# Hybrid pooling and stick-breaking trunk: earlier gate groups, layer-0 output products started inside the pooling phase, a third preloaded block for the last product, and a two-part final norm

A Trainium2 kernel in Tile, reviewed for correctness before it was run.

## The reference

~~~python
import math
import jax, jax.numpy as jnp
from jax import lax
import numpy as np
D_MODEL = 1024
BATCH = 1
SEQ = 1024
DEPTH = 2
N_MIXERS = 2
EXPAND = 2
D_INNER = EXPAND * D_MODEL
POOL_WINDOWS = (2, 4, 8, 16)
N_POOL_GROUPS = len(POOL_WINDOWS)
POOL_GROUP_DIM = D_INNER // N_POOL_GROUPS
SB_HEADS = 16
SB_QK_DIM = 64
SB_V_DIM = D_INNER // SB_HEADS
SB_QK_WIDTH = SB_HEADS * SB_QK_DIM
Q_BLOCK = 128
RMS_EPS = 1e-6
N_POOL_LAYERS = (DEPTH + 1) // 2
N_SB_LAYERS = DEPTH // 2
kernel_name = "hybrid_pool_stickbreaking_trunk"
def rms_norm(x, g):
    x32 = x.astype(jnp.float32)
    inv = lax.rsqrt(jnp.mean(x32 * x32, axis=-1, keepdims=True) + RMS_EPS)
    return (x32 * inv * g.astype(jnp.float32)).astype(x.dtype)
def causal_pool_minus_self(u, window):
    S = u.shape[1]
    u32 = u.astype(jnp.float32)
    c = jnp.cumsum(u32, axis=1)
    c_shift = jnp.pad(c, ((0, 0), (window, 0), (0, 0)))[:, :S]
    count = jnp.minimum(jnp.arange(S) + 1, window).astype(jnp.float32)
    mean = (c - c_shift) / count[None, :, None]
    return (mean - u32).astype(u.dtype)
def pooling_mixer(u, w_in, w_group, scale, w_out):
    B, S, _ = u.shape
    proj = u @ w_in
    xb, z = jnp.split(proj, 2, axis=-1)
    xg = xb.reshape(B, S, N_POOL_GROUPS, POOL_GROUP_DIM)
    pooled = jnp.stack(
        [causal_pool_minus_self(xg[:, :, gi], w) for gi, w in enumerate(POOL_WINDOWS)],
        axis=2)
    mixed = jnp.einsum('bsgi,gio->bsgo', pooled, w_group).reshape(B, S, D_INNER)
    y = mixed * scale * jax.nn.silu(z)
    return y @ w_out
def stick_breaking_attention(q, k, v):
    S = q.shape[2]
    scale = 1.0 / math.sqrt(q.shape[-1])
    n_blocks = S // Q_BLOCK
    outs = []
    for bi in range(n_blocks):
        q_lo = bi * Q_BLOCK
        k_len = q_lo + Q_BLOCK
        qb = q[:, :, q_lo:q_lo + Q_BLOCK].astype(jnp.float32)
        kb = k[:, :, :k_len].astype(jnp.float32)
        vb = v[:, :, :k_len].astype(jnp.float32)
        z = jnp.einsum('bhqd,bhkd->bhqk', qb, kb) * scale
        q_pos = q_lo + jnp.arange(Q_BLOCK)
        k_pos = jnp.arange(k_len)
        mask = k_pos[None, :] < q_pos[:, None]
        log_beta = jax.nn.log_sigmoid(z)
        log_om = jnp.where(mask, jax.nn.log_sigmoid(-z), 0.0)
        later = lax.cumsum(log_om, axis=3, reverse=True) - log_om
        a = jnp.where(mask, jnp.exp(log_beta + later), 0.0)
        outs.append(jnp.einsum('bhqk,bhkd->bhqd', a, vb))
    return jnp.concatenate(outs, axis=2).astype(v.dtype)
def stick_breaking_mixer(u, w_in, w_out):
    B, S, _ = u.shape
    proj = u @ w_in
    q, k, v, z = jnp.split(
        proj, [SB_QK_WIDTH, 2 * SB_QK_WIDTH, 2 * SB_QK_WIDTH + D_INNER], axis=-1)
    q = q.reshape(B, S, SB_HEADS, SB_QK_DIM).transpose(0, 2, 1, 3)
    k = k.reshape(B, S, SB_HEADS, SB_QK_DIM).transpose(0, 2, 1, 3)
    v = v.reshape(B, S, SB_HEADS, SB_V_DIM).transpose(0, 2, 1, 3)
    o = stick_breaking_attention(q, k, v)
    o = o.transpose(0, 2, 1, 3).reshape(B, S, D_INNER)
    y = o * jax.nn.silu(z)
    return y @ w_out
def setup_inputs(seed: int = 0) -> dict:
    key = jax.random.key(seed)
    ks = jax.random.split(key, 10)
    f32 = jnp.float32
    x = jax.random.normal(ks[0], (BATCH, SEQ, D_MODEL), f32)
    norm_g = 1.0 + 0.02 * jax.random.normal(ks[1], (DEPTH, D_MODEL), f32)
    pool_w_in = jax.random.normal(ks[2], (N_POOL_LAYERS, D_MODEL, 2 * D_INNER), f32) * D_MODEL ** -0.5
    pool_w = jax.random.normal(ks[3], (N_POOL_LAYERS, N_POOL_GROUPS, POOL_GROUP_DIM, POOL_GROUP_DIM), f32) * POOL_GROUP_DIM ** -0.5
    pool_scale = 1.0 + 0.02 * jax.random.normal(ks[4], (N_POOL_LAYERS, D_INNER), f32)
    pool_w_out = jax.random.normal(ks[5], (N_POOL_LAYERS, D_INNER, D_MODEL), f32) * D_INNER ** -0.5
    sb_w_in = jax.random.normal(ks[6], (N_SB_LAYERS, D_MODEL, 2 * SB_QK_WIDTH + 2 * D_INNER), f32) * D_MODEL ** -0.5
    sb_w_out = jax.random.normal(ks[7], (N_SB_LAYERS, D_INNER, D_MODEL), f32) * D_INNER ** -0.5
    norm_f = 1.0 + 0.02 * jax.random.normal(ks[8], (D_MODEL,), f32)
    return {"x": x, "norm_g": norm_g, "pool_w_in": pool_w_in, "pool_w": pool_w,
            "pool_scale": pool_scale, "pool_w_out": pool_w_out, "sb_w_in": sb_w_in,
            "sb_w_out": sb_w_out, "norm_f": norm_f}
def reference(x, norm_g, pool_w_in, pool_w, pool_scale, pool_w_out, sb_w_in, sb_w_out, norm_f):
    h = x
    for i in range(DEPTH):
        u = rms_norm(h, norm_g[i])
        j = i // N_MIXERS
        if i % N_MIXERS == 0:
            h = h + pooling_mixer(u, pool_w_in[j], pool_w[j], pool_scale[j], pool_w_out[j])
        else:
            h = h + stick_breaking_mixer(u, sb_w_in[j], sb_w_out[j])
    return rms_norm(h, norm_f)
_drawn_inputs = setup_inputs
def setup_inputs(seed=0):
    import zlib
    import numpy as np
    out = dict(_drawn_inputs(seed))
    spreads = {}
    factors = {'norm_g': 3.125, 'pool_scale': 5.804, 'norm_f': 2.996}
    for name, (base, spread) in spreads.items():
        noise = np.random.default_rng([zlib.crc32(name.encode()), seed]).standard_normal(out[name].shape)
        drawn = base * np.exp(spread * noise) if base else spread * noise
        out[name] = __import__('jax').numpy.asarray(drawn.astype(out[name].dtype))
    for name, factor in factors.items():
        out[name] = (out[name] * factor).astype(out[name].dtype)
    return out
~~~

## The kernel before

This version passed the check below.

~~~python
import math
from contextlib import ExitStack
import concourse.bass as bass
import concourse.tile as tile
from concourse import mybir
from concourse.masks import make_identity
from concourse._compat import with_exitstack
F32 = mybir.dt.float32
F32R = mybir.dt.float32r
AF = mybir.ActivationFunctionType
ALU = mybir.AluOpType
PSUM = bass.MemoryType.PSUM
P = 128
S = 1024
D = 1024
DI = 2048
NT = S // P
NK = D // P
NH = 16
DK = 64
WINDOWS = (2, 4, 8, 16)
EPS = 1e-6
ZSCALE = 1.0 / math.sqrt(DK)
@with_exitstack
def trunk(ctx, tc, x, xt, g, pw, pg, psc, pwo, sqk, sv, sz, swo, nf, out):
    nc = tc.nc
    act = nc.scalar.activation
    const = ctx.enter_context(tc.tile_pool(name="const", bufs=1))
    small = ctx.enter_context(tc.tile_pool(name="small", bufs=4))
    wspl = ctx.enter_context(tc.tile_pool(name="wspl", bufs=5))
    dram = ctx.enter_context(tc.tile_pool(name="dram", bufs=1, space=bass.MemoryType.DRAM))
    g_sb = const.tile([P, 2 * NK], F32, name="g_sb")
    nc.scalar.dma_start(g_sb, g)
    warm = const.tile([P, 1], F32, name="warm")
    nc.vector.memset(warm, 0.0)
    act(warm, warm, AF.Silu)
    sc_sb = const.tile([P, DI // P], F32, name="sc_sb")
    ident = const.tile([P, P], F32, name="ident")
    make_identity(nc, ident)
    mhalf = const.tile([P, 1], F32, name="mhalf")
    nc.gpsimd.memset(mhalf, -0.5)
    but_first = const.tile([P, 1], F32, name="but_first")
    nc.gpsimd.memset(but_first, 1.0)
    nc.gpsimd.affine_select(
        out=but_first, in_=but_first, pattern=[[0, 1]], base=P - 1, channel_multiplier=-1,
        compare_op=ALU.is_gt, fill=0.0)
    ratio = {}
    for w in WINDOWS:
        r = const.tile([P, w - 1], F32, name=f"ratio{w}")
        for j in range(w - 1):
            nc.gpsimd.memset(r[:, j:j + 1], w / (w - 1 - j))
        ratio[w] = r
    yd = {n: dram.tile([8, P, 512], F32, name=f"y{n}_dram") for n in range(8)}
    yd1 = {n: dram.tile([8, P, 512], F32, name=f"y{n}_dram1") for n in range(8)}
    wd1 = {n: dram.tile([8, P, 512], F32, name=f"w{n}_dram1") for n in (3, 5, 6, 7)}
    def mm3(ps, lh, ll, rh, rl, start, stop, more=False):
        nc.tensor.matmul(ps, lhsT=lh, rhs=rh, start=start, stop=False, skip_group_check=more)
        nc.tensor.matmul(ps, lhsT=lh, rhs=rl, start=False, stop=False, skip_group_check=more)
        nc.tensor.matmul(ps, lhsT=ll, rhs=rh, start=False, stop=stop, skip_group_check=more)
    def split(raw, pool=None, name="w"):
        pool = pool or wspl
        hi = pool.tile([P, 512], F32R, name=f"{name}_hi")
        lo = pool.tile([P, 512], F32R, name=f"{name}_lo")
        act(hi, raw, AF.Copy)
        nc.vector.tensor_tensor(lo, raw, hi, ALU.subtract)
        return hi, lo
    def raw_of(src, pool, name="w_raw", queue=nc.sync, **kw):
        raw = pool.tile([P, 512], F32, name=name, **kw)
        queue.dma_start(raw, src)
        return raw
    def rstd_of(parts):
        n = len(parts)
        ssq = small.tile([P, 2], F32, name="ssq")
        for i, part in enumerate(parts):
            junk = small.tile([P, 512], mybir.dt.bfloat16, name="junk", bufs=1)
            act(junk, part, AF.Square, accum_out=ssq[:, i:i + 1])
        if n == 2:
            nc.gpsimd.tensor_tensor(ssq[:, 0:1], ssq[:, 0:1], ssq[:, 1:2], ALU.add)
        ms = small.tile([P, 1], F32, name="ms")
        nc.gpsimd.tensor_scalar(ms, ssq[:, 0:1], 1.0 / D, EPS, ALU.mult, ALU.add)
        rs = small.tile([P, 1], F32, name="rs")
        nc.gpsimd.tensor_tensor(rs, ms, mhalf, ALU.pow)
        return rs
    xv = x.rearrange("(t p) c -> t p c", p=P)
    HALVES = (1, 0)
    def out_product(ps, operands, more=False, kbs=range(8)):
        for kb in kbs:
            (wh, wl), (yh, yl) = operands(kb)
            for t in range(4):
                ts_ = slice(t * P, (t + 1) * P)
                mm3(ps[t], yh[:, ts_], yl[:, ts_], wh, wl, kb == 0 and not more, kb == 7, more)
    ps_ctx = ExitStack()
    banks = ps_ctx.enter_context(tc.tile_pool(name="banks", bufs=8, space=PSUM))
    def bank():
        return banks.tile([P, 512], F32, name="bk")
    with tc.tile_pool(name="l0", bufs=2) as l0:
        B = {}
        G = {n: [None] * 4 for n in range(1, 8)}
        def u_tile(n, kb):
            t = tuple(l0.tile([P, 512], F32R, name=f"g{n}_{kb}{x_}", bufs=1) for x_ in "hl")
            G[n][kb] = t
            return t
        def pl_tile(dtype=F32):
            return l0.tile([P, 512], dtype, name="pl", bufs=16)
        def wide(i):
            return l0.tile([P, S + 16], F32, name="xb" if i % 2 else "wsum")
        def split_to(t, raw, scale=None):
            hi, lo = t
            if scale is None:
                act(hi, raw, AF.Copy)
                nc.vector.tensor_tensor(lo, raw, hi, ALU.subtract)
            else:
                act(hi, raw, AF.Copy, scale=scale)
                nc.vector.scalar_tensor_tensor(lo, in0=raw, scalar=scale, in1=hi, op0=ALU.mult, op1=ALU.subtract)
        def t0_tile():
            return l0.tile([P, S], F32, name="t0")
        def load_xt(k, l, n):
            j, kb = divmod(k, 4)
            t = B[j, l, kb] = pl_tile()
            nc.sync.dma_start(t, xt[k * P:(k + 1) * P, HALVES[l] * 512:HALVES[l] * 512 + 512])
            split_to(u_tile(n, kb), t, g_sb[:, k:k + 1])
        rsb = {}
        rss = {}
        def factors(l):
            ssq = small.tile([P, 4], F32, name="ssq4")
            for j in range(4):
                if l == 0 or j == 3:
                    t = wide(j)[:, :D]
                else:
                    t = l0.tile([P, S + 16], F32, name="old", bufs=1)[:, :D] if j == 0 else t0_tile()
                nc.sync.dma_start(t, xv[4 * HALVES[l] + j])
                act(t, t, AF.Square, accum_out=ssq[:, j:j + 1])
            rs = rss[l] = small.tile([P, 4], F32, name="rs4")
            nc.gpsimd.tensor_scalar(rs, ssq, 1.0 / D, EPS, ALU.mult, ALU.add)
            nc.gpsimd.tensor_tensor(rs, rs, mhalf.broadcast_to([P, 4]), ALU.pow)
        def spread(l):
            pt = bank()
            for j in range(4):
                nc.tensor.transpose(pt[:, j * P:(j + 1) * P], rss[l][:, j:j + 1].broadcast_to([P, P]), ident)
            rsb[l] = l0.tile([P, 512], F32, name="w_raw" if l else "rsb", bufs=3 if l else 1)
            act(rsb[l], pt, AF.Copy)
        def to_u(k, l):
            j, kb = divmod(k, 4)
            t = B[j, l, kb]
            nc.vector.scalar_tensor_tensor(
                t, in0=t, scalar=g_sb[:, k:k + 1], in1=rsb[l], op0=ALU.mult, op1=ALU.mult)
        def u_split(n, kb, raw):
            split_to(u_tile(n, kb), raw)
        def product(ps, w, n, more=False):
            for kb in range(4):
                ks = slice(kb * P, (kb + 1) * P)
                mm3(ps, w[0][:, ks], w[1][:, ks], *G[n][kb], kb == 0 and not more, kb == 3, more)
        def tmp():
            return l0.tile([P, 512], F32, name="avx", bufs=4)
        def scaled(d, ps, l, fn):
            d = d[:, HALVES[l] * 512:HALVES[l] * 512 + 512]
            nc.vector.tensor_tensor(d, ps, rsb[l], ALU.mult)
            if fn != AF.Copy:
                act(d, d, fn)
        def sums(a11, a21, a22):
            s1 = l0.tile([P, 512], F32, name="w_raw", bufs=3)
            nc.gpsimd.tensor_tensor(s1, a21, a22, ALU.add)
            nc.gpsimd.tensor_tensor(a21, a21, a11, ALU.add)
            nc.gpsimd.tensor_tensor(a11, a11, s1, ALU.add)
            return s1
        class Group:
            def __init__(self, c):
                self.c, self.a = c, {}
            def load(self, i, j):
                self.a[i, j] = raw_of(pw[self.c + i][:, j * 512:j * 512 + 512], l0, "a_raw", bufs=6)
            def rest(self, dst, fn):
                self.load(0, 0)
                p1 = bank()
                product(p1, split(self.a[0, 0]), 1)
                v = tmp()
                nc.vector.tensor_tensor(v, p1, rsb[0], ALU.mult)
                self.load(1, 0)
                self.load(1, 1)
                a11, a21, a22 = self.a[0, 0], self.a[1, 0], self.a[1, 1]
                s1 = sums(a11, a21, a22)
                add = nc.gpsimd.tensor_tensor
                def out(i, l, in0, in1):
                    half = HALVES[l]
                    d = dst[i][:, half * 512:half * 512 + 512]
                    nc.vector.tensor_tensor(d, in0, in1, ALU.subtract)
                    if fn != AF.Copy:
                        act(d, d, fn)
                p6, p7, p5 = bank(), bank(), bank()
                product(p6, split(a11), 6)
                nc.vector.tensor_tensor(v, p6, v, ALU.subtract)
                product(p7, split(a21), 7)
                x_ = tmp()
                nc.vector.tensor_tensor(x_, v, p7, ALU.subtract)
                product(p5, split(s1), 5)
                out(1, 1, x_, p5)
                self.load(0, 1)
                product(p1, split(self.a[0, 1]), 2, True)
                scaled(dst[0], p1, 0, fn)
                a12 = self.a[0, 1]
                add(a12, a12, a11, ALU.add)
                product(p7, split(a22), 4, True)
                out(1, 0, v, p7)
                product(p5, split(a12), 3, True)
                out(0, 1, p5, v)
        def xb_tile(name="xb", bufs=2):
            t = l0.tile([P, S + 16], F32, name=name, bufs=bufs)
            nc.gpsimd.memset(t[:, S:], 0.0)
            return t
        def pool_block(gi, c, xb, pooled):
            w = WINDOWS[gi]
            cur, d = xb, 1
            while d < w:
                nxt = l0.tile([P, S + 16], F32, name="wsum")
                n = S + 16 - 2 * d + 1 if 2 * d < w else S
                n = min(n, S + 16 - d)
                nc.vector.tensor_tensor(nxt[:, :n], cur[:, :n], cur[:, d:d + n], ALU.add)
                cur, d = nxt, 2 * d
            nc.vector.tensor_tensor(cur[:, S - w + 1:S], cur[:, S - w + 1:S], ratio[w], ALU.mult)
            nc.vector.scalar_tensor_tensor(
                cur[:, :S], in0=cur[:, :S], scalar=1.0 / w, in1=xb[:, :S], op0=ALU.mult, op1=ALU.subtract)
            for half in range(2):
                cs = slice(half * 512, half * 512 + 512)
                hi, lo = pooled[c, half] = pl_tile(F32R), pl_tile(F32R)
                act(hi, cur[:, cs], AF.Copy)
                nc.vector.tensor_tensor(lo, cur[:, cs], hi, ALU.subtract)
        def mixed(gi, o, pooled, t0):
            kb = gi * 4 + o
            gh, gl = split(raw_of(pg[kb], l0, bufs=3))
            for half in range(2):
                cs = slice(half * 512, half * 512 + 512)
                ps = bank()
                for i in range(4):
                    ks = slice(i * P, (i + 1) * P)
                    mm3(ps, gh[:, ks], gl[:, ks], *pooled[i, half], i == 0, i == 3)
                nc.vector.scalar_tensor_tensor(
                    t0[:, cs], in0=ps, scalar=sc_sb[:, kb:kb + 1], in1=t0[:, cs], op0=ALU.mult, op1=ALU.mult)
            b = t0[:, 512:], t0[:, :512]
            j, kb = divmod(kb, 8)
            sub = nc.gpsimd.tensor_tensor
            def put(n, t):
                nc.sync.dma_start(yd[n][kb], t)
            put((1, 2)[j], b[0])
            put((0, 3)[j], b[1])
            if j == 0:
                sub(b[1], b[0], b[1], ALU.subtract)
                put(5, b[1])
            else:
                o = l0.tile([P, S + 16], F32, name="old", bufs=1)
                for n in range(2):
                    nc.sync.dma_start(o[:, n * 512:n * 512 + 512], yd[n][kb])
                b12, b11 = o[:, :512], o[:, 512:S]
                sub(b12, b[1], b12, ALU.subtract)
                put(7, b12)
                sub(b11, b12, b11, ALU.add)
                put(6, b11)
                sub(b[0], b11, b[0], ALU.subtract)
                put(4, b[0])
        first = [0, 16]
        fw = {}
        def first_w(j):
            for a, c in enumerate(first):
                for i in range(2):
                    raw = raw_of(pw[c + i][:, j * 512:j * 512 + 512], l0, "a_raw", bufs=6)
                    n = (7, 5)[a]
                    t = fw[a, i, j] = tuple(
                        l0.tile([P, 512], F32R, name=f"g{n}_{2 * i + j}{x_}", bufs=1) for x_ in "hl")
                    split_to(t, raw)
                    if j == 0:
                        load_xt(2 * a + i, 0, 1)
                    else:
                        load_xt(4 + 2 * a + i, 0, 2)
        def first_mm(ps, a, i, k, n):
            wh, wl = fw[a, i, k // 4]
            ks = slice(k % 4 * P, k % 4 * P + P)
            mm3(ps, wh[:, ks], wl[:, ks], *G[n[k // 4]][k % 4], k == 0, k == NK - 1)
        c1 = {(a, i): bank() for a in range(2) for i in range(2)}
        for j in range(2):
            first_w(j)
            if j:
                factors(0)
                factors(1)
                for k in range(NK):
                    load_xt(k, 1, (4, 3)[k // 4])
            for k in range(4 * j, 4 * j + 4):
                if k == 6:
                    spread(0)
                for a, i in c1:
                    first_mm(c1[a, i], a, i, k, (1, 2))
        c2 = {}
        for a in range(2):
            for i in range(2):
                ps = c2[a, i] = bank()
                for k in range(NK):
                    first_mm(ps, a, i, k, (4, 3))
                if a + i == 0:
                    spread(1)
        nc.sync.dma_start(sc_sb, psc)
        dve = nc.vector.tensor_tensor
        t3 = []
        for k in range(NK):
            to_u(k, 0)
        for kb in range(4):
            to_u(kb, 1)
            to_u(4 + kb, 1)
            if kb % 2 == 0:
                t3 += [x_[:, n * 512:n * 512 + 512] for x_ in [wide(0)] for n in range(2)]
            dve(t3[kb], B[1, 1, kb], B[0, 1, kb], ALU.subtract)
            dve(B[0, 1, kb], B[0, 0, kb], B[0, 1, kb], ALU.subtract)
            dve(B[0, 0, kb], t3[kb], B[0, 0, kb], ALU.add)
            u_split(6, kb, B[0, 0, kb])
        firsts = [[xb_tile() for _ in range(2)], [t0_tile() for _ in range(2)]]
        fns = AF.Copy, AF.Silu
        for i in range(2):
            scaled(firsts[1][i], c1[1, i], 0, fns[1])
        for kb in range(4):
            u_split(7, kb, t3[kb])
        for i in range(2):
            scaled(firsts[0][i], c1[0, i], 0, fns[0])
            scaled(firsts[0][i], c2[0, i], 1, fns[0])
        for kb in range(4):
            u_split(5, kb, B[0, 1, kb])
        for i in range(2):
            scaled(firsts[1][i], c2[1, i], 1, fns[1])
        for kb in range(4):
            dve(B[0, 0, kb], B[0, 0, kb], B[1, 0, kb], ALU.subtract)
            u_split(4, kb, B[0, 0, kb])
        for kb in range(4):
            u_split(3, kb, B[1, 1, kb])
        for gi in range(len(WINDOWS)):
            pooled = {}
            for cp in range(2):
                if gi + cp:
                    dst = [xb_tile("old" if gi == 0 and i else "xb", 2 - (gi == 0 and i)) for i in range(2)]
                    Group(gi * 4 + 2 * cp).rest(dst, AF.Copy)
                else:
                    dst = firsts[0]
                for i in range(2):
                    pool_block(gi, 2 * cp + i, dst[i], pooled)
            for op in range(2):
                if gi == 3 and op == 1:
                    y1 = []
                    for kb in range(4):
                        t = wide(kb)
                        raw, hi = t[:, :512], t[:, 512:S].bitcast(F32R)
                        nc.sync.dma_start(raw, yd[1][kb])
                        split_to((hi, raw.bitcast(F32R)), raw)
                        y1.append((hi, raw.bitcast(F32R)))
                if gi + op:
                    dst = [t0_tile() for _ in range(2)]
                    Group(16 + gi * 4 + 2 * op).rest(dst, AF.Silu)
                else:
                    dst = firsts[1]
                for i in range(2):
                    if gi == 3 and op + i == 2:
                        pa = [bank() for _ in range(4)]
                        out_product(pa, lambda kb: (
                            split(raw_of(pwo[kb][:, :512], l0, "a_raw", bufs=6)), y1[kb]), kbs=range(4))
                    mixed(gi, 2 * op + i, pooled, dst[i])
    slots_ = ctx.enter_context(tc.tile_pool(name="slots", bufs=52, reuse_waits="tile"))
    def slot(dtype=F32):
        return slots_.tile([P, 512], dtype, name="slot")
    h, u = {}, {}
    def load_h(t, n):
        h[t, n] = slot()
        nc.sync.dma_start(h[t, n], xv[t][:, n * 512:n * 512 + 512])
    def rows(l):
        return range(4 * HALVES[l], 4 * HALVES[l] + 4)
    add = nc.gpsimd.tensor_tensor
    def masked(t, n, ps):
        if t < NT - 1:
            nc.vector.tensor_tensor(h[t, n], ps, h[t, n], ALU.add)
        else:
            nc.vector.scalar_tensor_tensor(
                h[t, n], in0=ps, scalar=but_first, in1=h[t, n], op0=ALU.mult, op1=ALU.add)
    def w_plane(n, kb, w, sums):
        i, j = {1: (0, 0), 2: (0, 1), 4: (1, 1)}.get(n, (0, 0))
        return sums[n][kb] if n in sums else w[8 * j + kb][:, i * 512:i * 512 + 512]
    with tc.tile_pool(name="ob", bufs=4, reuse_waits="tile") as ob:
        A = {}
        def load_a(i, j, kb, queue=nc.sync):
            t = A[i, j, kb] = slot()
            queue.dma_start(t, pwo[8 * j + kb][:, i * 512:i * 512 + 512])
        def operands(n, queue=nc.sync):
            i, j = {1: (0, 0), 6: (0, 0), 2: (0, 1), 3: (0, 1), 4: (1, 1), 5: (1, 1), 7: (1, 0)}[n]
            def of(kb):
                if n in (1, 2, 4):
                    load_a(i, j, kb, queue)
                if n == 4:
                    load_a(1, 0, kb)
                    if kb < 4:
                        load_a(0, 0, kb)
                wy = (split(A[i, j, kb]), split(raw_of(yd[n][kb], ob, "y_raw", queue), ob, "y"))
                if n == 4:
                    a11, a12, a21, a22 = (A[ij + (kb,)] for ij in ((0, 0), (0, 1), (1, 0), (1, 1)))
                    add(a22, a21, a22, ALU.add)
                    add(a21, a11, a21, ALU.add)
                    add(a11, a11, a22, ALU.add)
                    add(a12, a11, a12, ALU.add)
                return wy
            return of
        def tmp2(name):
            return ob.tile([P, 512], F32, name=name)
        out_product(pa, operands(1, nc.scalar), kbs=range(4, 8))
        v, p4, x_ = [], [], []
        for i in range(4):
            v.append(tmp2("v"))
            act(v[i], pa[i], AF.Copy)
        out_product(pa, operands(2), True)
        for i, t in enumerate(rows(0)):
            load_h(t, 0)
            masked(t, 0, pa[i])
        pc = [bank() for _ in range(4)]
        out_product(pc, operands(4))
        for i in range(4):
            p4.append(tmp2("p4"))
            act(p4[i], pc[i], AF.Copy)
        pb = [bank() for _ in range(4)]
        out_product(pb, operands(6))
        for i in range(4):
            nc.vector.tensor_tensor(v[i], pb[i], v[i], ALU.subtract)
        pc = [bank() for _ in range(4)]
        out_product(pc, operands(7))
        for i, t in enumerate(rows(0)):
            load_h(t, 1)
            x_.append(tmp2("x_"))
            nc.vector.tensor_tensor(x_[i], v[i], pc[i], ALU.subtract)
            nc.vector.tensor_tensor(p4[i], x_[i], p4[i], ALU.subtract)
            masked(t, 1, p4[i])
        def to_u1(l):
            xn = []
            for t in rows(l):
                rs = rstd_of([h[t, 0], h[t, 1]])
                for n in range(2):
                    xn.append(ob.tile([P, 512], F32, name="xn", bufs=8))
                    nc.vector.tensor_scalar_mul(xn[-1], h[t, n], rs)
            for k in range(NK):
                tp = bank()
                for j in range(4):
                    nc.tensor.transpose(
                        tp[:, j * P:(j + 1) * P], xn[2 * j + k // 4][:, k % 4 * P:(k % 4 + 1) * P], ident)
                gc = g_sb[:, NK + k:NK + k + 1]
                hi, lo = u[k, HALVES[l]] = slot(F32R), slot(F32R)
                act(hi, tp, AF.Copy, scale=gc)
                nc.vector.scalar_tensor_tensor(lo, in0=tp, scalar=gc, in1=hi, op0=ALU.mult, op1=ALU.subtract)
        pd = [bank() for _ in range(4)]
        out_product(pd, operands(5))
        for i, t in enumerate(rows(1)):
            load_h(t, 1)
            add(h[t, 1], h[t, 1], x_[i], ALU.add)
            nc.vector.tensor_tensor(h[t, 1], h[t, 1], pd[i], ALU.subtract)
        to_u1(0)
        out_product(pd, operands(3), True)
        for i, t in enumerate(rows(1)):
            load_h(t, 0)
            add(h[t, 0], h[t, 0], v[i], ALU.subtract)
            nc.vector.tensor_tensor(h[t, 0], pd[i], h[t, 0], ALU.add)
        to_u1(1)
    ps_ctx.close()
    act(warm, warm, AF.Sigmoid)
    ps_ctx = ExitStack()
    ps_d = ps_ctx.enter_context(tc.tile_pool(name="ps_d", bufs=3, space=PSUM, reuse_waits="tile"))
    ps_q = ps_ctx.enter_context(tc.tile_pool(name="ps_q", bufs=2, space=PSUM, reuse_waits="tile"))
    ps_t = ps_ctx.enter_context(tc.tile_pool(name="ps_t", bufs=2, space=PSUM, reuse_waits="tile"))
    ps_o = ps_ctx.enter_context(tc.tile_pool(name="ps_o", bufs=1, space=PSUM, reuse_waits="tile"))
    with tc.tile_pool(name="l1", bufs=1, reuse_waits="tile") as l1:
        def load_w(*srcs):
            return [split(raw_of(src[:, c:c + 512], l1, bufs=3))
                    for src in srcs for c in range(0, src.shape[-1], 512)]
        NPAIR = NH // 2
        qk, vt, gt = {}, {}, {}
        def qk_item(head, halves=(1, 0)):
            w2 = load_w(sqk[head])
            yield
            for half in halves:
                ps = ps_d.tile([P, 512], F32, name="pd")
                for k in range(NK):
                    wh, wl = w2[k // 4]
                    ks = slice(k % 4 * P, k % 4 * P + P)
                    mm3(ps, wh[:, ks], wl[:, ks], *u[k, half], k == 0, k == NK - 1)
                    if k % 2 and k < NK - 1:
                        yield
                q2 = l1.tile([P, 512], F32R, name="q2", bufs=4)
                kh = l1.tile([P, 512], F32R, name="kh", bufs=4)
                kl = l1.tile([P, 512], F32R, name="kl", bufs=4)
                act(kh[64:], ps[64:], AF.Copy)
                nc.vector.tensor_tensor(kl[64:], ps[64:], kh[64:], ALU.subtract)
                act(q2[:64], ps[:64], AF.Copy)
                nc.vector.tensor_tensor(q2[64:], ps[:64], q2[:64], ALU.subtract)
                nc.sync.dma_start(kh[:64].bitcast(F32), kh[64:].bitcast(F32))
                nc.sync.dma_start(kl[:64].bitcast(F32), kl[64:].bitcast(F32))
                qk[head, half] = (q2, kh, kl)
                yield
        def z_item(head, halves=(1, 0)):
            w2 = load_w(sz[head])
            yield
            for half in halves:
                ps = ps_d.tile([P, 512], F32, name="pd")
                for k in range(NK):
                    wh, wl = w2[k // 4]
                    ks = slice(k % 4 * P, k % 4 * P + P)
                    mm3(ps, wh[:, ks], wl[:, ks], *u[k, half], k == 0, k == NK - 1)
                    if k % 2 and k < NK - 1:
                        yield
                t1 = l1.tile([P, 512], F32, name="t1", bufs=5)
                act(t1, ps, AF.Sigmoid)
                nc.vector.tensor_tensor(t1, ps, t1, ALU.mult)
                gt[head, half] = t1
                yield
        v_w = {}
        def v_item(pr, pieces):
            if pr not in v_w:
                v_w[pr] = load_w(sv[2 * pr], sv[2 * pr + 1])
                yield
            for m in pieces:
                ps = ps_d.tile([P, 512], F32, name="pd")
                for tt in range(2):
                    ts_ = slice((2 * m + tt) % 4 * P, ((2 * m + tt) % 4 + 1) * P)
                    pv = ps[:, tt * 256:(tt + 1) * 256]
                    for k in range(NK):
                        wh, wl = v_w[pr][k // 2]
                        ks = slice(k % 2 * 256, k % 2 * 256 + 256)
                        uh, ul = u[k, m // 2]
                        mm3(pv, uh[:, ts_], ul[:, ts_], wh[:, ks], wl[:, ks], k == 0, k == NK - 1)
                        if k == 3 or (k == 7 and tt == 0):
                            yield
                vh = l1.tile([P, 2, 256], F32R, name="v_h", bufs=6)
                vl = l1.tile([P, 2, 256], F32R, name="v_l", bufs=6)
                pv = ps.rearrange("p (t c) -> p t c", t=2)
                act(vh, pv, AF.Copy)
                nc.vector.tensor_tensor(vl, pv, vh, ALU.subtract)
                vt[pr, m] = (vh, vl)
                yield
        w_a = {}
        def w_load(kb):
            w_a[kb] = {(i, j): raw_of(swo[8 * j + kb][:, i * 512:i * 512 + 512], l1, "ow", bufs=4)
                       for i in range(2) for j in range(2)}
            yield
        def w_sums(kb):
            a = w_a[kb]
            s1 = l1.tile([P, 512], F32, name="w_raw", bufs=3)
            add(s1, a[1, 0], a[1, 1], ALU.add)
            add(a[1, 0], a[1, 0], a[0, 0], ALU.add)
            yield
            add(a[0, 0], a[0, 0], s1, ALU.add)
            add(a[0, 1], a[0, 1], a[0, 0], ALU.add)
            yield
            for n, t in (5, s1), (7, a[1, 0]), (6, a[0, 0]), (3, a[0, 1]):
                nc.gpsimd.dma_start(wd1[n][kb], t)
        a1, p5 = [], []
        def first_product():
            ops = []
            for kb in range(8):
                ops.append([])
                for src in (w_plane(1, kb, swo, wd1), yd1[1][kb]):
                    raw = raw_of(src, l1, bufs=3)
                    hi, lo = slot(F32R), slot(F32R)
                    act(hi, raw, AF.Copy)
                    nc.vector.tensor_tensor(lo, raw, hi, ALU.subtract)
                    ops[kb].append((hi, lo))
                yield
            for kb in range(2):
                pair = []
                for src, name in ((wd1[5][kb], "kh"), (yd1[5][kb], "kl")):
                    raw, hi = raw_of(src, l1, "ow", bufs=4), l1.tile([P, 512], F32R, name=name, bufs=4)
                    lo = raw.bitcast(F32R)
                    act(hi, raw, AF.Copy)
                    nc.vector.tensor_tensor(lo, raw, hi, ALU.subtract)
                    pair.append((hi, lo))
                p5.append(pair)
            for t in range(4):
                ts_ = slice(t * P, (t + 1) * P)
                ps = ps_d.tile([P, 512], F32, name="pd")
                for kb in range(8):
                    (wh, wl), (yh, yl) = ops[kb]
                    mm3(ps, yh[:, ts_], yl[:, ts_], wh, wl, kb == 0, kb == 7)
                    if kb % 2:
                        yield
                a1.append(slot())
                act(a1[t], ps, AF.Copy)
        y_old = {}
        def put(n, kb, t):
            nc.gpsimd.dma_start(yd1[n][kb], t)
        def y_half(head, half):
            j, kb = divmod(head, 8)
            put(((0, 1), (3, 2))[j][half], kb, gt[head, half])
            if half and j:
                y_old[head] = [raw_of(yd1[n][kb], l1, "yo", bufs=2) for n in range(2)]
            elif not half:
                b = gt[head, 1], gt[head, 0]
                if j == 0:
                    t = l1.tile([P, 512], F32, name="yo", bufs=2)
                    add(t, b[0], b[1], ALU.subtract)
                    put(5, kb, t)
                else:
                    b12, b11 = y_old[head]
                    add(b12, b[1], b12, ALU.subtract)
                    put(7, kb, b12)
                    add(b11, b12, b11, ALU.add)
                    put(6, kb, b11)
                    add(b[0], b11, b[0], ALU.subtract)
                    put(4, kb, b[0])
        def groups(p):
            return [range(2 * p, 4), range(4, 8)] if p < 2 else [range(2 * p, 8)]
        class Slot:
            def __init__(self, head, p, gi, ks):
                self.head, self.p, self.gi, self.ks = head, p, gi, ks
                self.first, self.last = gi == 0, gi == len(groups(p)) - 1
                self.a = [None, None]
        carry = {}
        acc = {}
        def scores(s, r):
            i = 2 * s.p + r
            q2 = qk[s.head, i // 4][0]
            _, kh, kl = qk[s.head, s.ks[0] // 4]
            b0 = max(i, s.ks[0])
            n = (s.ks[-1] + 1 - b0) * P
            m = max(n, 256)
            k1 = (s.ks[-1] % 4 + 1) * P
            ql = q2[:, i % 4 * P:i % 4 * P + P]
            ps = ps_q.tile([P, 512], F32, name="pq")
            nc.tensor.matmul(ps[:, :m], lhsT=ql, rhs=kh[:, k1 - m:k1], start=True, stop=False)
            nc.tensor.matmul(ps[:, :m], lhsT=ql, rhs=kl[:, k1 - m:k1], start=False, stop=True)
            pz = ps[:, m - n:m]
            om = l1.tile([P, 513], F32, name="om", bufs=4)
            nc.gpsimd.memset(om[:, 0:1], 1.0)
            act(om[:, 1:1 + n], pz, AF.Sigmoid, scale=-ZSCALE)
            act(pz, pz, AF.Sigmoid, scale=ZSCALE)
            if s.first:
                nc.gpsimd.affine_select(
                    out=om[:, 1:1 + P], in_=om[:, 1:1 + P], pattern=[[1, P]], base=0,
                    channel_multiplier=-1, compare_op=ALU.is_gt, fill=1.0)
            nc.vector.tensor_tensor_scan(
                out=om[:, :1 + n], data0=om[:, :1 + n], data1=om[:, :1 + n],
                initial=1.0 if s.first else carry[r], op0=ALU.mult, op1=ALU.bypass)
            carry[r] = om[:, n:n + 1]
            nc.vector.tensor_tensor(om[:, :n], pz, om[:, :n], ALU.mult)
            if s.first:
                nc.gpsimd.affine_select(
                    out=om[:, :P], in_=om[:, :P], pattern=[[1, P]], base=0,
                    channel_multiplier=-1, compare_op=ALU.is_gt, fill=0.0)
            s.a[r] = (om, b0)
        ready = []
        def at_tiles():
            return (l1.tile([P, 512], F32R, name="at_h", bufs=3), l1.tile([P, 512], F32R, name="at_l", bufs=3))
        def zeroed():
            t = at_tiles()
            for x_ in t:
                nc.gpsimd.memset(x_[:, 384:].bitcast(F32), 0.0)
            ready.append(t)
        def turned(s, jp):
            j0 = s.ks[2 * jp]
            tp = ps_t.tile([P, 512], F32, name="pt")
            cut = j0 < s.a[1][1]
            for c, (r, j) in enumerate(((0, j0), (0, j0 + 1), (1, j0 + 1), (1, j0))):
                om, b0 = s.a[r]
                if j >= b0:
                    nc.tensor.transpose(tp[:, c * P:(c + 1) * P], om[:, (j - b0) * P:(j - b0 + 1) * P], ident)
            ah, al = ready.pop() if ready else at_tiles()
            n = 384 if cut else 512
            act(ah[:, :n], tp[:, :n], AF.Copy)
            nc.vector.tensor_tensor(al[:, :n], tp[:, :n], ah[:, :n], ALU.subtract)
            return ah, al
        def weighed(s, jp, ah, al):
            pr, a = divmod(s.head, 2)
            if s.first and jp == 0:
                acc["po"] = ps_o.tile([P, 512], F32, name="po")[:, :256]
            po = acc["po"]
            end = s.last and 2 * jp + 2 == len(s.ks)
            vh, vl = vt[pr, s.ks[2 * jp] // 2]
            vs = slice(a * P, (a + 1) * P)
            def cols(t, j):
                if j:
                    return t[:, P:3 * P]
                return t.rearrange("p (c q) -> p c q", q=P)[:, 0:4:3, :]
            for j in range(2):
                mm3(po, vh[:, j, vs], vl[:, j, vs], cols(ah, j), cols(al, j),
                    s.first and jp == 0 and j == 0, end and j == 1)
            if end:
                t1 = gt[s.head, s.p // 2][:, s.p % 2 * 256:s.p % 2 * 256 + 256]
                nc.vector.tensor_tensor(t1, po, t1, ALU.mult)
                if s.p % 2 == 0:
                    y_half(s.head, s.p // 2)
        order = []
        for pr in range(NPAIR):
            nxt = pr + 1
            a, b = 2 * pr, 2 * pr + 1
            va, qb, zb = (("v", pr, 0), v_item(pr, (1, 0))), (("q", b), qk_item(b)), (("z", b), z_item(b))
            order.append([va, qb, zb])
            if nxt < NPAIR:
                order.append([(("q", 2 * nxt), qk_item(2 * nxt)), (("z", 2 * nxt), z_item(2 * nxt)),
                              (("v", nxt, 1), v_item(nxt, (3, 2)))])
            else:
                order.append([(("p",), first_product())])
        for kb in range(8):
            order[1 + kb].insert(0, (("wl", kb), w_load(kb)))
            order[1 + kb].append((("ws", kb), w_sums(kb)))
        head0 = [(("q", 0, 1), qk_item(0, (1,))), (("z", 0, 1), z_item(0, (1,))), (("v", 0, 1), v_item(0, (3, 2))),
                 (("q", 0), qk_item(0, (0,))), (("z", 0), z_item(0, (0,)))]
        QUANTA = {"q": 9, "z": 9, "v": 9, "wl": 1, "ws": 2, "p": 24}
        queue = []
        done = set()
        def dense():
            while queue:
                key, gen = queue[0]
                try:
                    next(gen)
                    return True
                except StopIteration:
                    done.add(key)
                    queue.pop(0)
            return False
        def need(key):
            while key not in done:
                assert queue
                dense()
        queue += head0
        while dense():
            pass
        slots = []
        for head in range(NH):
            for p in (3, 2, 1, 0):
                for gi, ks in enumerate(groups(p)):
                    slots.append(Slot(head, p, gi, ks))
        def needs(s):
            pr = s.head // 2
            need(("q", s.head))
            need(("z", s.head))
            need(("v", pr, 1))
            if s.p < 2:
                need(("v", pr, 0))
        per_head = len(slots) // NH
        pending = []
        scores(slots[0], 0)
        scores(slots[0], 1)
        rate = 0
        for n, s in enumerate(slots):
            if n % per_head == 0:
                left = sum(QUANTA[key[0]] for key, _ in queue)
                queue += order[s.head]
                total = left + sum(QUANTA[key[0]] for key, _ in order[s.head])
                rate = total / (per_head * 6)
                due = 0.0
            steps = []
            if n + 1 < len(slots):
                steps += [lambda r=r: scores(slots[n + 1], r) for r in range(2)]
            for jp in range(len(s.ks) // 2):
                steps.append(lambda jp=jp: pending.append((s, jp, *turned(s, jp))))
                steps.append(lambda: len(pending) > 1 and weighed(*pending.pop(0)))
            needs(s)
            if s.first:
                zeroed()
            for i, step in enumerate(steps):
                if i < 2 and n + 1 < len(slots):
                    need(("q", slots[n + 1].head))
                step()
                due += rate * 6 / len(steps)
                while due >= 1:
                    dense()
                    due -= 1
        weighed(*pending.pop())
        while dense():
            pass
        ps_ctx.close()
        fb_ctx = ExitStack()
        fbanks = fb_ctx.enter_context(tc.tile_pool(name="fbanks", bufs=8, space=PSUM, reuse_waits="tile"))
        def four():
            return [fbanks.tile([P, 512], F32, name="fk") for _ in range(4)]
        pd = four()
        out_product(pd, lambda kb: p5[kb], kbs=range(2))
    with tc.tile_pool(name="fin", bufs=4, reuse_waits="tile") as fin:
        def operands(n):
            def of(kb):
                return (split(raw_of(w_plane(n, kb, swo, wd1), fin, bufs=6)),
                        split(raw_of(yd1[n][kb], fin, "y_raw", bufs=6), fin, "y"))
            return of
        nfb = []
        for n in range(2):
            nfb.append(fin.tile([P, 512], F32, name="nf", bufs=2))
            nc.sync.dma_start(nfb[n], nf[:, n * 512:n * 512 + 512].broadcast_to([P, 512]))
        ov = out.rearrange("(t p) c -> t p c", p=P)
        def finish(t):
            rs = rstd_of([h[t, 0], h[t, 1]])
            for n in range(2):
                cs = slice(n * 512, n * 512 + 512)
                nc.vector.scalar_tensor_tensor(
                    h[t, n], in0=h[t, n], scalar=rs, in1=nfb[n], op0=ALU.mult, op1=ALU.mult)
                nc.sync.dma_start(ov[t][:, cs], h[t, n])
        out_product(pd, operands(5), kbs=range(2, 8))
        for i, t in enumerate(rows(0)):
            add(h[t, 0], h[t, 0], a1[i], ALU.add)
        pb = four()
        out_product(pb, operands(6))
        v = a1
        for i in range(4):
            nc.vector.tensor_tensor(v[i], pb[i], v[i], ALU.subtract)
        pc = four()
        out_product(pc, operands(7))
        x_ = []
        for i in range(4):
            x_.append(fin.tile([P, 512], F32, name="x_"))
            nc.vector.tensor_tensor(x_[i], v[i], pc[i], ALU.subtract)
        out_product(pc, operands(4), True)
        for i, t in enumerate(rows(0)):
            nc.vector.tensor_tensor(pc[i], v[i], pc[i], ALU.subtract)
            masked(t, 1, pc[i])
        for i, t in enumerate(rows(1)):
            add(h[t, 1], h[t, 1], x_[i], ALU.add)
            nc.vector.tensor_tensor(h[t, 1], h[t, 1], pd[i], ALU.subtract)
        pa = four()
        out_product(pa, operands(2))
        for i, t in enumerate(rows(0)):
            masked(t, 0, pa[i])
            finish(t)
        for i, t in enumerate(rows(1)):
            add(h[t, 0], h[t, 0], v[i], ALU.subtract)
        ops = []
        for kb in range(8):
            ops.append([])
            for src, name in ((w_plane(3, kb, swo, wd1), "w_raw"), (yd1[3][kb], "y_raw")):
                raw = raw_of(src, fin, name, bufs=6)
                hi, lo = slot(F32R), slot(F32R)
                act(hi, raw, AF.Copy)
                nc.vector.tensor_tensor(lo, raw, hi, ALU.subtract)
                ops[kb].append((hi, lo))
        for i, t in enumerate(rows(1)):
            ts_ = slice(i * P, (i + 1) * P)
            for kb in range(8):
                (wh, wl), (yh, yl) = ops[kb]
                mm3(pd[i], yh[:, ts_], yl[:, ts_], wh, wl, False, kb == 7, True)
            nc.vector.tensor_tensor(h[t, 0], pd[i], h[t, 0], ALU.add)
            finish(t)
    fb_ctx.close()
def _blocks(w, rows, cols):
    import numpy as np
    K, N = w.shape
    w = w.reshape(K // rows, rows // P, P, N // cols, cols)
    return np.ascontiguousarray(w.transpose(3, 0, 2, 1, 4)).reshape(-1, P, rows // P * cols)
def kernel(x, norm_g, pool_w_in, pool_w, pool_scale, pool_w_out, sb_w_in, sb_w_out, norm_f):
    import numpy as np
    import concourse.bacc as bacc
    from concourse.bass_utils import run_bass_kernel_spmd
    a = {}
    a["x"] = np.ascontiguousarray(x[0, ::-1, :])
    a["xt"] = np.ascontiguousarray(x[0, ::-1, :].T)
    a["g"] = np.ascontiguousarray(norm_g.reshape(2 * NK, P).T)
    a["pw"] = _blocks(pool_w_in[0], D, P)
    a["pg"] = np.concatenate([_blocks(pool_w[0, i], 512, P) for i in range(4)])
    a["psc"] = np.ascontiguousarray(pool_scale[0].reshape(DI // P, P).T)
    a["pwo"] = np.ascontiguousarray(pool_w_out[0].reshape(DI // P, P, D))
    q, k, v, z = np.split(sb_w_in[0], [1024, 2048, 4096], axis=1)
    qk = np.concatenate([q.reshape(D, NH, DK), k.reshape(D, NH, DK)], axis=2).reshape(D, 2048)
    a["sqk"] = _blocks(qk, D, P)
    a["sv"] = _blocks(v, 512, 256)
    a["sz"] = _blocks(z, D, P)
    a["swo"] = np.ascontiguousarray(sb_w_out[0].reshape(DI // P, P, D))
    a["nf"] = np.ascontiguousarray(norm_f.reshape(1, D))
    nc = bacc.Bacc("TRN2", target_bir_lowering=False, num_devices=1, dynamic_dma_scratch_size=1024)
    arrays, args = {}, []
    for name, v_ in a.items():
        arrays[f"in_{name}"] = v_
        args.append(nc.dram_tensor(f"in_{name}", v_.shape, mybir.dt.from_np(v_.dtype), kind="ExternalInput").ap())
    args.append(nc.dram_tensor("out_0", (S, D), F32, kind="ExternalOutput").ap())
    with tile.TileContext(nc, schedule_with_timeline_sim=True) as tc:
        trunk(tc, *args)
    r = run_bass_kernel_spmd(nc, [arrays], core_ids=[0])
    return np.ascontiguousarray(r.results[0]["out_0"][::-1]).reshape(1, S, D)
~~~

## The change

The change aims to keep the tensor engine fed at the phase boundaries. Both gate groups of the first window are computed before its mixing. The last four blocks of output product 1 and the first two blocks of product 2 are loaded and split into input-plane buffers that are free by then, so all of product 1 and those two blocks can run before the pooling pool closes. Product 2 gets its own four banks, and product 1 is added to the residual separately. In the tail, a third block of product 5 is preloaded, and the second half-row's share of the final RMS norm is computed early.

~~~diff
--- before.py
+++ after.py
@@ -63,11 +63,11 @@
         lo = pool.tile([P, 512], F32R, name=f"{name}_lo")
         act(hi, raw, AF.Copy)
         nc.vector.tensor_tensor(lo, raw, hi, ALU.subtract)
         return hi, lo
-    def raw_of(src, pool, name="w_raw", queue=nc.sync, **kw):
+    def raw_of(src, pool, name="w_raw", **kw):
         raw = pool.tile([P, 512], F32, name=name, **kw)
-        queue.dma_start(raw, src)
+        nc.sync.dma_start(raw, src)
         return raw
     def rstd_of(parts):
         n = len(parts)
         ssq = small.tile([P, 2], F32, name="ssq")
@@ -118,8 +118,16 @@
             j, kb = divmod(k, 4)
             t = B[j, l, kb] = pl_tile()
             nc.sync.dma_start(t, xt[k * P:(k + 1) * P, HALVES[l] * 512:HALVES[l] * 512 + 512])
             split_to(u_tile(n, kb), t, g_sb[:, k:k + 1])
+        def early(src, raw, hi):
+            nc.sync.dma_start(raw, src)
+            split_to((hi, raw.bitcast(F32R)), raw)
+            return hi, raw.bitcast(F32R)
+        def in_g(src, n, kb):
+            t = tuple(l0.tile([P, 512], F32R, name=f"g{n}_{kb}{x_}", bufs=1) for x_ in "hl")
+            split_to(t, raw_of(src, l0, "a_raw", bufs=6))
+            return t
         rsb = {}
         rss = {}
         def factors(l):
             ssq = small.tile([P, 4], F32, name="ssq4")
@@ -233,9 +241,9 @@
                     ks = slice(i * P, (i + 1) * P)
                     mm3(ps, gh[:, ks], gl[:, ks], *pooled[i, half], i == 0, i == 3)
                 nc.vector.scalar_tensor_tensor(
                     t0[:, cs], in0=ps, scalar=sc_sb[:, kb:kb + 1], in1=t0[:, cs], op0=ALU.mult, op1=ALU.mult)
-            b = t0[:, 512:], t0[:, :512]
+            b = t0[:, 512:S], t0[:, :512]
             j, kb = divmod(kb, 8)
             sub = nc.gpsimd.tensor_tensor
             def put(n, t):
                 nc.sync.dma_start(yd[n][kb], t)
@@ -335,28 +343,31 @@
                 else:
                     dst = firsts[0]
                 for i in range(2):
                     pool_block(gi, 2 * cp + i, dst[i], pooled)
+            gates = [firsts[1]] if gi == 0 else []
             for op in range(2):
                 if gi == 3 and op == 1:
                     y1 = []
                     for kb in range(4):
                         t = wide(kb)
-                        raw, hi = t[:, :512], t[:, 512:S].bitcast(F32R)
-                        nc.sync.dma_start(raw, yd[1][kb])
-                        split_to((hi, raw.bitcast(F32R)), raw)
-                        y1.append((hi, raw.bitcast(F32R)))
-                if gi + op:
-                    dst = [t0_tile() for _ in range(2)]
-                    Group(16 + gi * 4 + 2 * op).rest(dst, AF.Silu)
-                else:
-                    dst = firsts[1]
+                        y1.append(early(yd[1][kb], t[:, :512], t[:, 512:S].bitcast(F32R)))
+                while len(gates) <= op or gi == 0 and len(gates) < 2:
+                    dst = [xb_tile() if gi == 0 else t0_tile() for _ in range(2)]
+                    Group(16 + gi * 4 + 2 * len(gates)).rest(dst, AF.Silu)
+                    gates.append(dst)
+                if gi == 3 and op == 1:
+                    ops1 = [(split(raw_of(pwo[kb][:, :512], l0, "a_raw", bufs=6)), y1[kb]) for kb in range(4)]
+                    ops1 += [(in_g(pwo[kb][:, :512], 6, kb - 4), in_g(yd[1][kb], 7, kb - 4)) for kb in range(4, 8)]
+                    ops2 = [(in_g(pwo[8 + kb][:, :512], 5, kb), in_g(yd[2][kb], 5, kb + 2)) for kb in range(2)]
                 for i in range(2):
                     if gi == 3 and op + i == 2:
                         pa = [bank() for _ in range(4)]
-                        out_product(pa, lambda kb: (
-                            split(raw_of(pwo[kb][:, :512], l0, "a_raw", bufs=6)), y1[kb]), kbs=range(4))
-                    mixed(gi, 2 * op + i, pooled, dst[i])
+                        out_product(pa, lambda kb: ops1[kb], kbs=range(4))
+                    mixed(gi, 2 * op + i, pooled, gates[op][i])
+        out_product(pa, lambda kb: ops1[kb], kbs=range(4, 8))
+        p2 = [bank() for _ in range(4)]
+        out_product(p2, lambda kb: ops2[kb], kbs=range(2))
     slots_ = ctx.enter_context(tc.tile_pool(name="slots", bufs=52, reuse_waits="tile"))
     def slot(dtype=F32):
         return slots_.tile([P, 512], dtype, name="slot")
     h, u = {}, {}
@@ -376,21 +387,22 @@
         i, j = {1: (0, 0), 2: (0, 1), 4: (1, 1)}.get(n, (0, 0))
         return sums[n][kb] if n in sums else w[8 * j + kb][:, i * 512:i * 512 + 512]
     with tc.tile_pool(name="ob", bufs=4, reuse_waits="tile") as ob:
         A = {}
-        def load_a(i, j, kb, queue=nc.sync):
+        def load_a(i, j, kb):
             t = A[i, j, kb] = slot()
-            queue.dma_start(t, pwo[8 * j + kb][:, i * 512:i * 512 + 512])
-        def operands(n, queue=nc.sync):
-            i, j = {1: (0, 0), 6: (0, 0), 2: (0, 1), 3: (0, 1), 4: (1, 1), 5: (1, 1), 7: (1, 0)}[n]
+            nc.sync.dma_start(t, pwo[8 * j + kb][:, i * 512:i * 512 + 512])
+        def operands(n):
+            i, j = {6: (0, 0), 2: (0, 1), 3: (0, 1), 4: (1, 1), 5: (1, 1), 7: (1, 0)}[n]
             def of(kb):
-                if n in (1, 2, 4):
-                    load_a(i, j, kb, queue)
+                if n in (2, 4):
+                    load_a(i, j, kb)
                 if n == 4:
                     load_a(1, 0, kb)
-                    if kb < 4:
-                        load_a(0, 0, kb)
-                wy = (split(A[i, j, kb]), split(raw_of(yd[n][kb], ob, "y_raw", queue), ob, "y"))
+                    load_a(0, 0, kb)
+                    if kb < 2:
+                        load_a(0, 1, kb)
+                wy = (split(A[i, j, kb]), split(raw_of(yd[n][kb], ob, "y_raw"), ob, "y"))
                 if n == 4:
                     a11, a12, a21, a22 = (A[ij + (kb,)] for ij in ((0, 0), (0, 1), (1, 0), (1, 1)))
                     add(a22, a21, a22, ALU.add)
                     add(a21, a11, a21, ALU.add)
@@ -399,17 +411,17 @@
                 return wy
             return of
         def tmp2(name):
             return ob.tile([P, 512], F32, name=name)
-        out_product(pa, operands(1, nc.scalar), kbs=range(4, 8))
         v, p4, x_ = [], [], []
         for i in range(4):
             v.append(tmp2("v"))
             act(v[i], pa[i], AF.Copy)
-        out_product(pa, operands(2), True)
+        out_product(p2, operands(2), kbs=range(2, 8))
         for i, t in enumerate(rows(0)):
             load_h(t, 0)
-            masked(t, 0, pa[i])
+            add(h[t, 0], h[t, 0], v[i], ALU.add)
+            masked(t, 0, p2[i])
         pc = [bank() for _ in range(4)]
         out_product(pc, operands(4))
         for i in range(4):
             p4.append(tmp2("p4"))
@@ -557,12 +569,13 @@
                     act(hi, raw, AF.Copy)
                     nc.vector.tensor_tensor(lo, raw, hi, ALU.subtract)
                     ops[kb].append((hi, lo))
                 yield
-            for kb in range(2):
+            for kb in range(3):
                 pair = []
                 for src, name in ((wd1[5][kb], "kh"), (yd1[5][kb], "kl")):
-                    raw, hi = raw_of(src, l1, "ow", bufs=4), l1.tile([P, 512], F32R, name=name, bufs=4)
+                    raw = raw_of(src, l1, "ow", bufs=4) if kb < 2 else raw_of(src, l1, bufs=3)
+                    hi = l1.tile([P, 512], F32R, name=name if kb < 2 else "q2", bufs=4)
                     lo = raw.bitcast(F32R)
                     act(hi, raw, AF.Copy)
                     nc.vector.tensor_tensor(lo, raw, hi, ALU.subtract)
                     pair.append((hi, lo))
@@ -765,9 +778,9 @@
         fbanks = fb_ctx.enter_context(tc.tile_pool(name="fbanks", bufs=8, space=PSUM, reuse_waits="tile"))
         def four():
             return [fbanks.tile([P, 512], F32, name="fk") for _ in range(4)]
         pd = four()
-        out_product(pd, lambda kb: p5[kb], kbs=range(2))
+        out_product(pd, lambda kb: p5[kb], kbs=range(3))
     with tc.tile_pool(name="fin", bufs=4, reuse_waits="tile") as fin:
         def operands(n):
             def of(kb):
                 return (split(raw_of(w_plane(n, kb, swo, wd1), fin, bufs=6)),
@@ -777,16 +790,28 @@
         for n in range(2):
             nfb.append(fin.tile([P, 512], F32, name="nf", bufs=2))
             nc.sync.dma_start(nfb[n], nf[:, n * 512:n * 512 + 512].broadcast_to([P, 512]))
         ov = out.rearrange("(t p) c -> t p c", p=P)
+        def part(t, n):
+            ssq = small.tile([P, 2], F32, name="ssq")[:, :1]
+            junk = small.tile([P, 512], mybir.dt.bfloat16, name="junk", bufs=1)
+            act(junk, h[t, n], AF.Square, accum_out=ssq)
+            return ssq
+        shares = small.tile([P, NT], F32, name="shares", bufs=1)
+        rest = {t: shares[:, t:t + 1] for t in range(NT)}
+        def half_norm(t):
+            nc.gpsimd.tensor_scalar(rest[t], part(t, 1), 1.0 / D, EPS, ALU.mult, ALU.add)
         def finish(t):
-            rs = rstd_of([h[t, 0], h[t, 1]])
+            rs = small.tile([P, 1], F32, name="rs")
+            nc.vector.scalar_tensor_tensor(
+                rs, in0=part(t, 0), scalar=1.0 / D, in1=rest[t], op0=ALU.mult, op1=ALU.add)
+            nc.gpsimd.tensor_tensor(rs, rs, mhalf, ALU.pow)
             for n in range(2):
                 cs = slice(n * 512, n * 512 + 512)
                 nc.vector.scalar_tensor_tensor(
                     h[t, n], in0=h[t, n], scalar=rs, in1=nfb[n], op0=ALU.mult, op1=ALU.mult)
                 nc.sync.dma_start(ov[t][:, cs], h[t, n])
-        out_product(pd, operands(5), kbs=range(2, 8))
+        out_product(pd, operands(5), kbs=range(3, 8))
         for i, t in enumerate(rows(0)):
             add(h[t, 0], h[t, 0], a1[i], ALU.add)
         pb = four()
         out_product(pb, operands(6))
@@ -802,11 +827,13 @@
         out_product(pc, operands(4), True)
         for i, t in enumerate(rows(0)):
             nc.vector.tensor_tensor(pc[i], v[i], pc[i], ALU.subtract)
             masked(t, 1, pc[i])
+            half_norm(t)
         for i, t in enumerate(rows(1)):
             add(h[t, 1], h[t, 1], x_[i], ALU.add)
             nc.vector.tensor_tensor(h[t, 1], h[t, 1], pd[i], ALU.subtract)
+            half_norm(t)
         pa = four()
         out_product(pa, operands(2))
         for i, t in enumerate(rows(0)):
             masked(t, 0, pa[i])
~~~

## The check

The check is the build for the chip, then a run in the instruction-level simulator with its race detector on. The run must end, and the outputs must be finite and agree with the reference within bounds. The ways it can end:

A. it passes
B. a data race: two accesses to the same memory (SBUF, PSUM or DRAM) that nothing orders, a PSUM bank conflict among them
C. a semaphore race: a wait that different increments can meet, or an increment or clear that is not ordered with a wait and can change what the wait sees
D. deadlock or hang: instructions wait on each other for ever, whether the build finds the cycle, the simulator stops, or the run times out
E. NaN or inf turns up in an output or on the way
F. wrong values: finite, but they differ from the reference by more than the check allows
G. a read of memory that was never written or still holds another tile's data, or an access out of bounds
H. the build refuses the kernel: no space, an operand or instruction that the hardware rules do not allow, or a check of the builder such as low-precision accumulation
I. the chip stops the program with an error

## The review, before the run

**SBUF space.** The only new tag is `shares`, [P, 8] fp32 with bufs=1 in `small`, which is 32 bytes per partition.
- The tightest phase is `l0`. The g planes take 56 × 2048 = 114688 and `pl` takes 32768. `xb` and `wsum` take 8320 each, `t0` 8192 and `old` 4160. `w_raw` takes 6144, `rsb` 2048, `avx` 8192 and `a_raw` 12288. The sum is 205120.
- `wspl` adds 20480, `const` about 896 and `small` 1664 + 32. The total is about 228192.
- The limit is 229376 less the 1024-byte scratch, so at most 228352. It fits by at most 160 bytes.
- The `l1` phase comes to about 228000. This narrow margin deserves the least trust.

**Reuse of g tiles by `in_g`.** Tags g6, g7 and g5 have bufs=1. `ops1` and `ops2` are built after the `while` loop has emitted the last `Group(30)`, the final reader of `G`. The new tiles therefore wait only on earlier matmuls. Names are distinct: g6_0..3, g7_0..3, and g5_0..1 against g5_2..3.

**DRAM reads.** `yd[1][4..7]` is written by window 1's mixing and `yd[2][0..1]` by window 2's. Both are emitted before they are read in window 3.

**`wspl` (5 slots).** `ops1[0..3]` hold four pairs, and `mixed(3,2)` takes the fifth. `mixed(3,3)` comes after `out_product(pa, …, kbs=range(4))`, which frees the four. There is no cycle.

**`xb` gates at gi=0.** The `xb` order is firsts[0] (2 tiles), one for cp=1, then the two gates. Every earlier one is released by a `pool_block` already emitted. Window 1's `xb` tiles wait on `mixed(0,2)` and `mixed(0,3)`, also emitted earlier. The wider tile is handled by `t0[:, 512:S]`. Both halves of each gate are written by `rest`. The `while` yields groups 18, 20, 22, 24, 26, 28 and 30, as before.

**PSUM.** `pa` (4) and `p2` (4) fill the eight banks once `mixed(3,3)` frees its two. `pc` follows the copies `act(v[i], pa[i], AF.Copy)`. `p2` starts at kb 0 and stops at kb 7 across the two calls. `pa` does the same in 0..3 and 4..7. No bank sees a second start.

**Weights.** `operands(4)` needs all four planes per kb. (0,1) comes from `operands(2)` for kb 2..7 and from the new `if kb < 2` load otherwise. (0,0) is now loaded for all eight. Peak slots are 32 A + 4 h = 36 of 52.

**Masking of P1.** `add(h[t, 0], h[t, 0], v[i], ALU.add)` bypasses `but_first`. At position 0 the window sum is the value itself, times w, times 1/w, minus itself. With w a power of two, that is exactly 0. So y and P1 are exactly zero there. `v` is overwritten by P6 − P1 only after this read.

**Third p5 block.** It holds two `w_raw` of 3 and two `q2` of 4.
- `first_product` is the last queue item, so nothing needs `w_raw` afterwards.
- It is queued at head 15, when all of head 14's scores have been emitted. Head 15 holds two `q2`, leaving exactly two.
- `wd1[5][2]` and `yd1[5][2]` were written long before.
- The later call starts at `range(3, 8)`, so no block is counted twice or skipped.

**Final norm.** `h[t,1]` is final when `half_norm(t)` runs, for both row sets. The result is ssq0/D + (ssq1/D + EPS), with EPS counted once. Each `shares` column is written before `finish` reads it. `ssq` (4) and `junk` (1) rotate in code order. No later step alters `h[t,1]` before the scaling.

**Other.** No caller still passes `queue`. The hi/lo operands remain F32R writes, including the bitcast `lo`.

Chances: A 89%, B 1%, C 1%, D 3%, E 0.5%, F 2%, G 0.5%, H 2.5%, I 0.5%.

Forecast: A

## The result

The version passed the check. It also gave the right result on a Trainium2 chip.

## Why

The run passed and the chip gave the right result. No variant with a part left out is shown, so every "would have" below rests on reading and was not run.

**Reused g planes.** `in_g` makes new tiles under names such as `g6_0h`, each with `bufs=1`. `ops1` and `ops2` are built after the `while` loop has issued the last gate group, which is the last reader of `G`. For their slots the new writes therefore wait on matmuls already issued. Built before that loop, the new tiles would have had to wait for planes the last group had yet to multiply.

**Lifetime of those planes.** They belong to pool `l0`. Both `out_product(pa, lambda kb: ops1[kb], kbs=range(4, 8))` and the first two blocks of `p2` stand inside that `with`. One indent less would have used tiles of a closed pool.

**Split slots.** `wspl` has five slots per tag. `ops1` keeps four pairs there, and the other four blocks go to g planes. `mixed(3, 2)` takes the fifth pair. Five preloaded pairs would have left none. In code order `mixed(3, 2)` comes first and would be the waiter. The holders are the `ops1` pairs, read by the later `out_product(pa, …)`, whose `bk` banks are first written after those of `mixed(3, 2)`. That is a cycle.

**PSUM groups.** `pa` stays open across `mixed(3, 3)`, and `p2` across the end of the pool. Each accumulator is a [P, 512] fp32 tile, a whole bank. The Trainium skill's PSUM page says a starting matmul clears the written bits of its whole bank on the quadrants it writes, so sharing a bank would have lost sums. `kb == 0 and not more` starts each group once, and `kb == 7` ends it once. `pa` and `p2` take four banks each, and `pc` follows the copies out of `pa`.

**Gate tiles.** In the first window the second gate pair is S + 16 columns wide. `b = t0[:, 512:S], t0[:, :512]` keeps both halves at 512. The old `t0[:, 512:]` would have given 528 columns against 512 in `sub` and in the store.

**Product 1 apart from product 2.** `add(h[t, 0], h[t, 0], v[i], ALU.add)` skips `but_first`. At position 0 the pooled value is xb·w·(1/w) − xb with w a power of two, so it is exactly zero, and product 1's row is zero too. `v` still holds P1 there and becomes P6 − P1 only later.

**Weight planes.** Product 2 now puts plane (0, 1) into `A` only for kb 2 to 7, so `if kb < 2: load_a(0, 1, kb)` supplies the two that product 4's sums need. Without it the lookup in `A` would have failed while building.

**Third preloaded block.** Its `lo` halves keep two of three `w_raw` slots and its `hi` halves two of four `q2` slots. Head 15 uses the other two. The resumed product starts at `range(3, 8)`. Left at 2, block 2 would have been added twice.

**Final norm.** `half_norm(t)` follows the last write of `h[t, 1]` before `finish` scales it. It stores ssq1/D + EPS in that row tile's own column of `shares`, and `finish` adds ssq0/D. EPS enters once.

The evidence does not settle how many SBUF bytes remain, how large the numerical error was, or whether the change runs faster.

## On a chip

A simulator pass leaves open what the silicon does with real timing and with PSUM state left by an earlier kernel; the Trainium skill's PSUM page says data and written bits persist across kernels, and in the code each new accumulation group begins with a starting matmul. The reported chip run gave the right result, which closes this for that run only.

## The review in hindsight

The forecast was right. The deciding steps were counts: four `ops1` pairs plus one for `mixed(3,2)` against five `wspl` slots, `pa` and `p2` against eight banks, and two `q2` for the third block beside head 15's two. The argument that "y and P1 are exactly zero there" closed the most likely source of wrong values, the unmasked add.

The place given least trust, the narrow SBUF margin (at most 160 bytes in `l0`, with `l1` put at about 228000 bytes), was sound to flag. The passing build shows that it fits but not by how much.

Two points were thin. "There is no cycle" for `wspl` was stated from the slot count and issue order, without naming the bank order that makes a fifth pair dangerous. "Peak slots are 32 A + 4 h = 36 of 52" covers only the layer-0 products: later, unchanged code needs more of that pool, with 16 `h` and 32 `u` tiles. Neither affects the forecast.

## What to carry to other kernels

When operands are preloaded into buffers another phase has finished with, find the last reader of each old tile and confirm that it is issued before the new tile is written, and that the new reader stands inside the pool's scope. Count slots for everything held across the intervening work, including what that work itself takes. When an accumulation is split over several calls, check that the block ranges meet without overlap, that start occurs once, at the first block, that the last block has a stop, and that no other group starts in the same PSUM bank on the same quadrants while this one is open. When a term is moved out of a masked sum, show that the mask did nothing for it.
